# A change to a kernel

A Trainium2 kernel in raw Bass. Each change is traced through the code before it is run; then its result is given, and at the end why.

## The inputs

From the reference program:

~~~python
D_MODEL = 1024
BATCH = 1
SEQ = 512
DEPTH = 1
D_MIX = D_MODEL
D_HG = D_MIX // 2
HG_HEAD_DIM = 128
HG_HEADS = D_HG // HG_HEAD_DIM
D_RG = D_MIX - D_HG
RG_BLOCKS = 8
RG_BLOCK_DIM = D_RG // RG_BLOCKS
RG_CONV_W = 4
RG_CONV_LEFT = RG_CONV_W // 2
RG_C = 8.0
D_FF = 2816
CHUNK = 64
EPS = 1e-6
N_MOD = 9
IN_COLS = 5 * D_HG + 2 * D_RG
kernel_name = "hymba_hgrn2_rglru_macaron_adaln"
~~~

The reference program's inputs, by name, type and shape:

~~~text
x: float32 [1, 512, 1024]
c: float32 [1, 1024]
w_ada: float32 [1, 1024, 9216]
b_ada: float32 [1, 9216]
ffn1_norm: float32 [1, 1024]
ffn1_w1: float32 [1, 1024, 2816]
ffn1_w3: float32 [1, 1024, 2816]
ffn1_w2: float32 [1, 2816, 1024]
mix_norm: float32 [1, 1024]
w_in: float32 [1, 1024, 3584]
hg_lb_fwd: float32 [2, 512]
hg_lb_bwd: float32 [2, 512]
hg_out_norm: float32 [1, 128]
rg_conv_w: float32 [1, 4, 512]
rg_conv_b: float32 [1, 512]
rg_wa_fwd: float32 [1, 8, 64, 64]
rg_ba_fwd: float32 [1, 512]
rg_wx_fwd: float32 [1, 8, 64, 64]
rg_bx_fwd: float32 [1, 512]
rg_lam_fwd: float32 [1, 512]
rg_wa_bwd: float32 [1, 8, 64, 64]
rg_ba_bwd: float32 [1, 512]
rg_wx_bwd: float32 [1, 8, 64, 64]
rg_bx_bwd: float32 [1, 512]
rg_lam_bwd: float32 [1, 512]
w_out: float32 [1, 1024, 1024]
ffn2_norm: float32 [1, 1024]
ffn2_w1: float32 [1, 1024, 2816]
ffn2_w3: float32 [1, 1024, 2816]
ffn2_w2: float32 [1, 2816, 1024]
final_norm: float32 [1024]
~~~

## The kernel

This version passes the check below. Parts that the changes do not touch are left out, as marked.

~~~python
from contextlib import ExitStack
from itertools import islice
import numpy as np
import concourse.bass as bass
from concourse import mybir
F32 = mybir.dt.float32
F32R = mybir.dt.float32r
U8 = mybir.dt.uint8
ALU = mybir.AluOpType
ACT = mybir.ActivationFunctionType
P = 128
HALF = P // 2
T = 512
HT = T // 2
D = 1024
FF = 2816
KD = D // P
KF = FF // P
TC = T // P
HEADS = 4
RT = 4
N_MOD = 9
# ... lines 23 to 25 left out
PHASE = 128
# ... lines 27 to 30 left out
PLAIN = 4
# ... lines 32 to 40 left out
PAIRS = (KF - PLAIN) // 2
GROUPS = 2 * PAIRS
# ... lines 43 to 57 left out
DOWN_ROWS, MIX_ROWS = 40, 8
# ... lines 59 to 67 left out
def build(nc, xt, wu, ws, wada, c_rows, vecs_in, bd_in, consts_in, out):
    with ExitStack() as ctx:
# ... lines 70 to 78 left out
        def sem(name):
            return ctx.enter_context(nc.semaphore(name))
# ... lines 81 to 86 left out
        for name, group, wide, grouped, by in (("whi", "hi4", whiw, hi4w, 64), ("wlo", "lo4", wlow, lo4w, 192)):
            first = on_line(place[0], PHASE)
            grouped.append(at(group, [P, 2, UNIT + GAP], F32R, first + by)[0])
            place[0] = first
# ... lines 91 to 118 left out
        rows, _ = at("rows", [P, 2, T], F32, off)
# ... lines 120 to 129 left out
        uhi, ulo = (at(f"u{part}", [P, KD, T], F32R, arena + (PLAIN + KD * p) * T * 4)[0] for p, part in enumerate(("hi", "lo")))
# ... lines 131 to 134 left out
        sraw_a = (sraw_a0, raw[:].rearrange("p u (q n) -> p (u q) n", q=2))
# ... lines 136 to 170 left out
        masks, _ = at("masks", [P, 5, 32], U8, off)
        fine, _ = at("fine", [P, TC, 32], F32, off + 192)
        off += 7 * P
        resets, off = at("resets", [P, T], F32, off)
        osb, osq = tmp[:, 0, :], tmp[:, 1, :]
        sg, off = at("sg", [P, HEADS, T], F32, off)
        xc, off = at("xc", [P, RT, T], F32, off)
        rxp, off = at("rxp", [P, RT, T + 4], F32, off)
        hr, _ = at("hr", [P, RT, T], F32, off - RT * (T + 4) * 4)
        gg, _ = at("gg", [P, RT, T], F32, off)
        ra, off = at("ra", [P, RT, T], F32, off)
        on, _ = at("on", [P, HEADS, T], F32, off)
        rt, off = at("rt", [P, RT, T], F32, off)
        ri, off = at("ri", [P, RT, T], F32, off)
        mask_f = dif[:].rearrange("p a l t -> p (a l t)")[:, 0:5 * 32]
        a2 = tmp
        bd, off = at("bd", [P, 2, RT, P], F32, off)
        xsw, off = at("xsw", [P, 2, T], F32, off)
        psum = ctx.enter_context(nc.psum_tensor("psum", [P, 8, T], F32))
        bank = [psum[:, b, :] for b in range(8)]
        def modq(q):
            return bank[6][:, 4 + 4 * q:8 + 4 * q]
        def of_block(t, q):
            return t[:, 0:2 * KD].rearrange("p (m d) -> p m d", m=2)[:, :, 2 * q:2 * q + 2]
        def sums(n):
            return bank[(6, 7, 4, 7, 7)[n]][:, 0:TC]
        def rb(n):
            return bank[(7, 7, 5, 7, 7)[n]]
        def cols(hf):
            return slice(hf * HT, hf * HT + HT)
        def squares(n):
            return sq if n == 2 else sq2
        def half_sums(n, hf):
            return bank[6 + hf][:, 0:2]
        def half_rb(n, hf):
            return bank[6 + hf][:, 0:HT]
        def half_out(n, d, hf):
            return bank[(4, 5, 3, 4)[2 * hf + d - 6]][:, 0:HT]
        V_BANK = (2, 5, 3, 4)
        SQUARES_AT = (0, 8, 18, 26)
        ADDED_AT = (0, 4, 7, 13)
        USED_AT = (0, 3, 7, 8)
        SLOT2 = (0, 1, 2, 3, 2, 3, 1, 3)
        FREED2 = (0, 0, 0, 0, 1, 1, 2, 3)
        ROOTS_AT = (0, 1, 3, 4)
        X_AT = (0, 0, 10, 18)
        def x_at(n, d, hf=0):
            return X_AT[n] + d + 1 + 2 * hf
        def scaled(n, d):
            if n == 2 and d % 3 == 2:
                return csum[:, 0:T]
            return tmp[:, d % (3 if n == 2 else 2), :]
        def tile_at(n, d, hf):
            if n == 1:
                return KD + (d + 5 if d >= 4 else d + 1 + 4 * hf)
            return KD + 12 + d + 1
        vecs_loaded, mix_loaded = sem("vecs_loaded"), sem("mix_loaded")
        x_loaded = [sem(f"x_loaded{i}") for i in range(4)]
        first_loaded = [sem(f"first_loaded{i}") for i in range(4 * BLOCKS)]
        rows_done, rows_copied, rows_added = sem("rows_done"), sem("rows_copied"), sem("rows_added")
        block_summed, block_ready, cs32_zero = sem("block_summed"), sem("block_ready"), sem("cs32_zero")
        late_added = sem("late_added")
        extra_loaded = [sem(f"extra_loaded{i}") for i in range(2)]
        ada_loaded = [sem(f"ada_loaded{i}") for i in range(4)]
        raw_loaded = [sem(f"raw_loaded{i}") for i in range(2)]
        hi_done, lo_done, unit_used = sem("hi_done"), sem("lo_done"), sem("unit_used")
        ones_set, cs_done, small_done = sem("ones_set"), sem("cs_done"), sem("small_done")
        ada_added, mod_ready = sem("ada_added"), sem("mod_ready")
        cols_ready = sem("cols_ready")
        c_loaded, csr_loaded, csr_done = sem("c_loaded"), sem("csr_loaded"), sem("csr_done")
        sq_done, sq_added, sq_used = sem("sq_done"), sem("sq_added"), sem("sq_used")
        rms_done, rinv_done = sem("rms_done"), sem("rinv_done")
        rb_done, htmp_done = sem("rb_done"), sem("htmp_done")
        hhi_done, hlo_done = sem("hhi_done"), sem("hlo_done")
        zq_done, gelu_done = sem("zq_done"), sem("gelu_done")
# ... lines 246 to 253 stand in the diff
        h32_done, t32_done, fhi_done, flo_done = sem("h32_done"), sem("t32_done"), sem("fhi_done"), sem("flo_done")
        x_ready, out_ready, stored = sem("x_ready"), sem("out_ready"), sem("stored")
        masks_set = sem("masks_set")
        v_copied, z_evac, rxp_zero = sem("v_copied"), sem("z_evac"), sem("rxp_zero")
        conv_step, xc_ready = sem("conv_step"), sem("xc_ready")
        uhi_done, ulo_done = sem("uhi_done"), sem("ulo_done")
        sh_hi_done, sh_lo_done = sem("sh_hi_done"), sem("sh_lo_done")
        sh_copied, sh_added, first_scaled = sem("sh_copied"), sem("sh_added"), sem("first_scaled")
        rb_copied = sem("rb_copied")
        xsw_loaded = [sem(f"xsw_loaded{i}") for i in range(2)]
        gates_summed, gate_evac, tanh_done, a_done = sem("gates_summed"), sem("gate_evac"), sem("tanh_done"), sem("a_done")
        a2_done, one_a2, root_done = sem("a2_done"), sem("one_a2"), sem("root_done")
        rg_step, rg_scanned = sem("rg_step"), sem("rg_scanned")
        clamped, k_done, ln_done = sem("clamped"), sem("k_done"), sem("ln_done")
        cum_step, cum_ready, tot_ready, etot_done = sem("cum_step"), sem("cum_ready"), sem("tot_ready"), sem("etot_done")
        odd_done = sem("odd_done")
        dif_done, dec_done, qk_done, far_done = sem("dif_done"), sem("dec_done"), sem("qk_done"), sem("far_done")
        scored, blk_copied, blk_masked = sem("scored"), sem("blk_copied"), sem("blk_masked")
        pv_done, osb_done, osq_done, osum_done = sem("pv_done"), sem("osb_done"), sem("osq_done"), sem("osum_done")
        orms_done, orinv_done, orb_done = sem("orms_done"), sem("orinv_done"), sem("orb_done")
        on_step, on_done, yrg_done, yhi_done, y_ready = (sem("on_step"), sem("on_done"), sem("yrg_done"),
                                                         sem("yhi_done"), sem("y_ready"))
        def vec(name, i=0, n=1):
            return vecs[:, VEC[name] + i:VEC[name] + i + n]
        def mod(name, i=0, n=1):
            m = MODS.index(name) * KD + i
            return mods[:, m:m + n]
        SHIFT = ("sh1", "sh2", "sh3")
        STEPS = 4 + len(LEVELS)
        COARSE = (3, 4)
        W = 32
        PHASES, FINE = STEPS - 1, STEPS - 1 - COARSE[-1]
        STEPS_AT = ([[0], [1, 2]] + [[g + 1] for g in range(2, 10)],
                    [[0, 1], [2], [3, 4], [5, 6], [7], [8, 9], [10]])
        QG_COUNT = {z: 1 + sum(w in "qg" for w, _ in Z_UNITS[:m]) for m, z in enumerate(Z_UNITS) if z[0] in "qg"}
        Z_ACT_AT = ((0, 3, 5, 7, 8), (0, 3, 4, 6, 9), (0, 3, 5, 7, 9))
        Z_DVE_AT = ((2, 5, 5, 8, 10), (1, 4, 5, 8, 10), (1, 4, 5, 8, 10))
        def gate_bank(dr, ct):
            return 6 - 4 * (dr and ct % 2)
        def evac_wait(eng, h, s):
            if s <= COARSE[-1]:
                eng.wait_ge(blk_copied, 4 * h + min(s, 3) + 1)
            else:
                eng.wait_ge(blk_masked, (FINE + 1) * h + s - COARSE[-1])
        def quarter(j, s, q):
            if isinstance(j, int):
                return ws[8 * j + 4 * s + q]
            return ws[bass.ds(8 * j + (4 * s + q), 1)].rearrange("a p n -> p (a n)")
        def twice(ap):
            return ap.unsqueeze(1).broadcast_to([P, 2, T])
        def opens(j):
            return isinstance(j, int) and j % PAIRS == 0
        def pair(t, n, j):
            first = PLAIN - GROUPS * n
            if isinstance(j, int):
                return t[:, 2 * j + first:2 * j + first + 2, :].rearrange("p a t -> p (a t)")
            return t[:, bass.ds(2 * j + first, 2), :].rearrange("p a t -> p (a t)")
        def sum_bank(i, s):
            a = 4 - 4 * s
            b, half = ((a, 0), (a + 1, 0), (a + 1, 1), (a + 2, 0), (3, s), (a + 2, 1), (a, 0))[i]
            return bank[b][:, cols(half)]
        def three_banks(s):
            return psum[:, 5 - 4 * s:7 - 4 * s, :].rearrange("p b (h t) -> p (b h) t", h=2)
        h_left, h_right = h32[:, :, 0:HT], h32[:, :, HT:T]
        def tokens(i, k):
            if i in (B21, B12, B11):
                return tuple(t[:, k + (4 if i == B21 else 0), cols(i == B12)] for t in (hhi, hlo))
            return tuple(forms[:, i - 1, p, k * HT:(k + 1) * HT] for p in range(2))
        FORM_ORDER = ((T1, 0), (NT3, 3), (T2, 1), (NT4, 2))
        def phase(h, s):
            return PHASES * h + (s if s < 4 else s - 1)
        def score_bank(h, s):
            return bank[4 + phase(h, s) % 2]
        def phase_before(h, s, n):
            p = phase(h, s) - n
            return (p // PHASES, (0, 1, 2, 4, 5, 6, 7, 8, 9, 10)[p % PHASES]) if p >= 0 else None
        def decays(h, e):
            return psum[:, 2:4, :] if 0 < h < 3 and e % 2 else dec[:, e % 2]
        block = ctx.enter_context(nc.Block())
        @block.sync
        def _(sp_):
            sp_.dma_start(vecs[:], vecs_in).then_inc(vecs_loaded, 16)
            sp_.dma_start(ident[:], consts_in[:, 0:P]).then_inc(vecs_loaded, 16)
            for i in range(4):
                n = KD // 4
                sp_.dma_start(x[:, n * i:n * i + n, :], xt[n * P * i:n * P * i + n * P].rearrange("(d p) t -> p d t", p=P)
                              ).then_inc(x_loaded[i], 16)
            for q in range(BLOCKS):
                for i in range(4):
                    n = 4 * q + i
                    sp_.dma_start(early[:, q, 2 * i:2 * i + 2, :].rearrange("p k c -> p (k c)"), wada[n]
                                  ).then_inc(first_loaded[n], 16)
                if q < 2:
                    for u in range(2):
                        sp_.dma_start((raw, raw2)[q][:, u, :], wu[2 * q + u]
                                      ).then_inc((raw_loaded, extra_loaded)[q][u], 16)
                if q == LAST - 1:
                    sp_.dma_start(csr0[:], c_rows).then_inc(c_loaded, 16)
            def unit_pair(j):
                for s in range(2):
                    sp_.wait_ge(lo_done, 2 * j + (s - 1))
                    sp_.dma_start(raw[:, s, :], wu[bass.ds(2 * j + s, 1)].rearrange("a p n -> p (a n)")
# ... lines 356 to 364 stand in the diff
            for n in range(2):
                u_down = DOWN_AT[n]
                with sp_.Fori(2 if n == 0 else U_DOWN1 // 2 + 1, u_down // 2 - 1) as j:
                    unit_pair(j)
                if n == 0:
                    sp_.wait_ge(lo_done, 5)
                load_group(PAIRS * n, 0)
                with sp_.Fori(u_down // 2 - 1, u_down // 2) as j:
                    unit_pair(j)
                sp_.wait_ge(lo_done, u_down)
                load_group(PAIRS * n, 1)
                with sp_.Fori(PAIRS * n + 1, PAIRS * (n + 1)) as j:
                    for s in range(2):
                        load_group(j, s)
                sp_.wait_ge(slo_done, 4 * GROUPS * (n + 1) - 2)
                for u in (u_down, u_down + 1):
                    sp_.dma_start(raw[:, u % 2, :], wu[u]).then_inc(raw_loaded[u % 2], 16)
            with sp_.Fori(U_DOWN2 // 2 + 1, N_UNITS // 2) as j:
                unit_pair(j)
            for hf in range(2):
                for d in range(KD):
                    sp_.wait_ge(out_ready, KD * hf + d + 1)
                    sp_.dma_start(out[d * P:(d + 1) * P, cols(hf)], outt[:, d, cols(hf)]).then_inc(stored, 16)
            sp_.wait_ge(stored, 16 * 2 * KD)
        @block.gpsimd
        def _(pool):
            def add_third_squares():
                for i, (dst, src, behind) in enumerate(((slice(0, 2), slice(2, 4), 4), (0, 1, 4), (2, 3, 6), (0, 2, 6),
                                                        (0, 1, 7), (0, 3, 8))):
                    pool.wait_ge(sq_done, SQUARES_AT[2] + behind)
                    if i:
                        pool.wait_ge(sq_added, ADDED_AT[2] + i)
                    nc.gpsimd.tensor_tensor(sq[:, dst, :], sq[:, dst, :], sq[:, src, :], ALU.add).then_inc(sq_added, 1)
            def add_squares(n, part):
                sq = squares(n)
                if part == 0:
                    pool.wait_ge(sq_done, SQUARES_AT[n] + 4)
                    nc.gpsimd.tensor_tensor(sq[:, 0:2, :], sq[:, 0:2, :], sq[:, 2:4, :], ALU.add).then_inc(sq_added, 1)
                    pool.wait_ge(sq_added, ADDED_AT[n] + 1)
                    nc.gpsimd.tensor_tensor(sq[:, 0, :], sq[:, 0, :], sq[:, 1, :], ALU.add).then_inc(sq_added, 1)
# ... lines 405 to 433 stand in the diff
                pool.dma_start(ada[r % 4][:], wada[16 + r]).then_inc(ada_loaded[r % 4], 16)
            def down_rows(n):
                pool.wait_ge(slo_done, 4 * GROUPS * (n + 1))
                pool.dma_start(csr[:], c_rows).then_inc(csr_loaded, 16)
                first, behind = (0, DOWN_ROWS) if n == 0 else (DOWN_ROWS + MIX_ROWS, 8 * (N_MOD - 2))
                for r in range(first, behind):
                    if r == first + 2:
                        pool.wait_ge(prod_done, PRODUCTS * GROUPS * (n + 1))
                    load_row(r)
                    if r == 28:
                        add_squares(1, 0)
            up_sums(0)
            down_rows(0)
            add_squares(1, 1)
            pool.wait_ge(unit_used, U_MIX)
            pool.wait_ge(sq_used, USED_AT[2])
            pool.dma_start(bd[:], bd_in).then_inc(mix_loaded, 16)
            pool.dma_start(mask_f, consts_in[:, P + T:P + T + 5 * 32]).then_inc(mix_loaded, 16)
            pool.dma_start(resets[:], consts_in[:, P:P + T]).then_inc(mix_loaded, 16)
            def square_a(dr, ct):
                gi = RT * dr + ct
                pool.wait_ge(a_done, gi + 1)
                if gi >= 2:
                    pool.wait_ge(one_a2, gi - 1)
                nc.gpsimd.tensor_tensor(a2[:, ct % 2, :], ra[:, ct, :], ra[:, ct, :], ALU.mult).then_inc(a2_done, 1)
            for r in range(DOWN_ROWS, DOWN_ROWS + MIX_ROWS):
                load_row(r)
            for ct in range(RT):
                square_a(0, ct)
            for ct in range(RT):
                square_a(1, ct)
            add_third_squares()
            up_sums(1)
            down_rows(1)
            add_squares(3, 0)
            add_squares(3, 1)
        @block.scalar
        def _(act):
            def hi(j, slot):
                act.wait_ge(raw_loaded[slot], 16 if isinstance(j, int) and j == 0 else 16 * j)
                if not (isinstance(j, int) and j == 0):
                    act.wait_ge(unit_used, 2 * j + (slot - 1))
                nc.scalar.activation(whi[:, slot, :], raw[:, slot, :], ACT.Copy).then_inc(hi_done, 1)
            def hi_u(u):
                if u < N_UNITS:
                    hi(u // 2, u % 2)
            def square(n, d):
                act.wait_ge(x_ready, x_at(n, d))
                if n == 2 and d >= 4:
                    act.wait_ge(sq_added, ADDED_AT[n] + FREED2[d])
                else:
                    act.wait_ge(sq_used, USED_AT[n] + (d >= 4))
                slot = SLOT2[d] if n == 2 else d % 4
                nc.scalar.activation(squares(n)[:, slot, :], x[:, d, :], ACT.Square).then_inc(sq_done, 1)
            def u_upper(d):
                act.wait_ge(x_ready, x_at(2, d))
                nc.scalar.activation(uhi[:, d, :], x[:, d, :], ACT.Copy, scale=scale[:, 2 * KD + d:2 * KD + d + 1]
                                     ).then_inc(uhi_done, 1)
            def shift_upper():
                act.wait_ge(mod_ready, 5)
                nc.scalar.activation(sh_parts[:, :, 0], mod("sh3", 0, KD), ACT.Copy).then_inc(sh_hi_done, 1)
            def square_half(n, d, hf):
                act.wait_ge(x_ready, x_at(n, d, hf))
                nc.scalar.activation(squares(n)[:, d % 4, cols(hf)], x[:, d, cols(hf)], ACT.Square).then_inc(sq_done, 1)
            def root_half(n, hf):
                act.wait_ge(sq_used, USED_AT[n] + 3 + hf)
                nc.scalar.activation(rms[:, 2 * hf:2 * hf + 2], half_sums(n, hf), ACT.Sqrt, bias=epst[:],
                                     scale=1.0 / D).then_inc(rms_done, 1)
            def root(n):
                act.wait_ge(sq_used, USED_AT[n] + (1 if n == 2 else 3))
                nc.scalar.activation(rms[:], sums(n), ACT.Sqrt, bias=epst[:], scale=1.0 / D).then_inc(rms_done, 1)
            def first_square(d):
                act.wait_ge(x_loaded[d // 2], 16)
                nc.scalar.activation(sq0[:, d, :], x[:, d, :], ACT.Square).then_inc(sq_done, 1)
            def hi_extra(slot):
                act.wait_ge(extra_loaded[slot], 16)
                nc.scalar.activation(whi2[:, slot, :], raw2[:, slot, :], ACT.Copy).then_inc(hi_done, 1)
            def h_copy(n, d):
                nc.scalar.activation(h32[:, d, :], scaled(n, d), ACT.Identity, bias=mod(SHIFT[n], d)).then_inc(h32_done, 1)
            def first_h(d):
                act.wait_ge(block_ready, 2 * (d // 2) + 1)
                act.wait_ge(htmp_done, d + 1)
                nc.scalar.activation(hhi[:, d, :], tmp[:, d % 2, :], ACT.Identity, bias=mod("sh1", d)).then_inc(hhi_done, 1)
            def rows_copy(q):
                act.wait_ge(rows_done, 2 * q + 1)
                if q >= 2:
                    act.wait_ge(block_summed, q - 1)
                nc.scalar.activation(rows[:, q % 2, :], bank[4], ACT.Copy).then_inc(rows_copied, 1)
            def h_upper(n, d, hf=0):
                act.wait_ge(htmp_done, tile_at(n, d, hf))
                at_ = cols(hf) if n == 1 and d < 4 else slice(0, T)
                nc.scalar.activation(hhi[:, d, at_], scaled(n, d)[:, at_], ACT.Identity,
                                     bias=mod(SHIFT[n], d)).then_inc(hhi_done, 1)
            def turn(n, u):
                for d in (6, 7):
                    square_half(n, d, 0)
                root_half(n, 0)
                if n == 1:
                    hi_u(u)
                square_half(n, 6, 1)
                if n == 1:
                    for d in range(3):
                        h_upper(n, d, 0)
                square_half(n, 7, 1)
                if n == 1:
                    h_upper(n, 3, 0)
                    hi_u(u + 1)
                root_half(n, 1)
                if n == 1:
                    for d in range(KD):
                        h_upper(n, d, 1)
                        if d == 4:
                            hi_u(u + 2)
            def hi_second(slot):
                act.wait_ge(raw_loaded[slot], 32)
                act.wait_ge(unit_used, slot + 1)
                nc.scalar.activation(whi[:, slot, :], raw[:, slot, :], ACT.Copy).then_inc(hi_done, 1)
            def up_step(n, f, fp, i):
                j = (U_FFN1, U_FFN2)[n] // 2 + 2 * i + fp
                is_early = n == 0 and f < 2
                is_last = f == PLAIN - 1
                if n and f == 0:
                    act.wait_ge(first_scaled, 1)
                    act.wait_ge(sh_added, 1)
                    nc.scalar.activation(silu_of, silu_of, ACT.Silu, bias=sh_sum[:, 0:1]).then_inc(silu_done, 1)
                    hi(j + 2, 0)
                    act.wait_ge(gate_prod, PLAIN + 1)
                    nc.scalar.activation(ghi2[:, f, :], g32_of, ACT.Copy).then_inc(ghi_done, 1)
                    return
                if is_last or n and f == 1:
                    pass
                elif not is_early:
                    hi(j + 1, 0)
                elif f:
                    hi_second(0)
                act.wait_ge(unit_used, 2 * j + 1)
                if n or f:
                    act.wait_ge(gate_prod, f + PLAIN * n)
                nc.scalar.activation(silu_of, bank[fp], ACT.Silu).then_inc(silu_done, 1)
                if is_last:
                    group_upper(PAIRS * n, 0, 0)
                    group_upper(PAIRS * n, 0, 1)
                elif not is_early:
                    hi(j + 1, 1)
                elif f:
                    hi_second(1)
                act.wait_ge(gate_prod, f + (PLAIN * n + 1))
                nc.scalar.activation(ghi2[:, f, :], g32_of, ACT.Copy).then_inc(ghi_done, 1)
            def group_upper(j, s, part):
                if opens(j) and s == 0:
                    if part < 2:
                        act.wait_ge(unit_used, DOWN_AT[j // PAIRS] - 1 + part)
                else:
# ... lines 587 to 594 stand in the diff
                    src, dst = xs[:], hix[:, 0:2, :]
                else:
                    src, dst = sraw_b[s][:], hix[:, 2, :]
                nc.scalar.activation(dst, src, ACT.Copy).then_inc(shi_done, 1)
            def first_copy(j, s):
                act.wait_ge(prod_done, 14 * j + (7 * s + 1))
                if not opens(j):
                    act.wait_ge(evac_done, 8 * j + (4 * s - 7))
                nc.scalar.activation(p1c[:, s, :], sum_bank(0, s), ACT.Copy).then_inc(p1_copied, 1)
            def group_silu(j):
                act.wait_ge(prod_done, 14 * j + 7)
                if opens(j):
                    act.wait_ge(gate_prod, PLAIN * (j // PAIRS + 1))
                else:
                    act.wait_ge(g2_done, 2 * j)
                nc.scalar.activation(silu2[:, 0:HT], sum_bank(6, 0), ACT.Silu).then_inc(silu2_done, 1)
                act.wait_ge(evac_done, 8 * j + 4)
                nc.scalar.activation(silu2[:, HT:2 * T], csum[:, HT:2 * T], ACT.Silu).then_inc(silu2_done, 1)
            def g2_upper(n, i):
                j = PAIRS * n + i
                act.wait_ge(g2_done, 2 * j + 2)
                act.wait_ge(prod_done, PRODUCTS * (GROUPS * (n + 1) - 1) + min(i // 2 + 2, 5))
                nc.scalar.activation(pair(ghi2, n, j), pair(g2, n, j), ACT.Copy).then_inc(g2hi_done, 1)
            def form_upper(n, i):
                f, t = FORM_ORDER[i]
                act.wait_ge(t32_done, 4 * n + i + 1)
                nc.scalar.activation(forms[:, f - 1, 0, :], t32[:, t, :], ACT.Copy).then_inc(fhi_done, 1)
            def group_phase(j, s, last=False):
                first_copy(j, s)
                if last:
                    n = j // PAIRS
                    act.wait_ge(prod_done, PRODUCTS * (GROUPS * (n + 1) - 1) + 2)
                    hi_u(DOWN_AT[n])
                    act.wait_ge(prod_done, PRODUCTS * (GROUPS * (n + 1) - 1) + 4)
                    hi_u(DOWN_AT[n] + 1)
                    act.wait_ge(csr_loaded, 16 * (n + 1))
                    nc.scalar.activation(csr[:], csr[:], ACT.Silu).then_inc(csr_done, 1)
                    return
                for part in range(4):
                    group_upper(j + s, 1 - s, part)
                if s == 0:
                    group_silu(j)
            def ffn_up(n):
                j0 = PAIRS * n
                for f in range(PLAIN):
                    up_step(n, f, f % 2, f // 2)
                    if 0 < f < 3:
                        form_upper(n, 2 * f - 2)
                        form_upper(n, 2 * f - 1)
                group_upper(j0, 0, 2)
                group_upper(j0, 0, 3)
                nc.scalar.preload_act_table(ACT.Silu)
                group_phase(j0, 0)
                group_phase(j0, 1)
                with act.Fori(j0 + 1, j0 + PAIRS - 1) as j:
                    group_phase(j, 0)
                    group_phase(j, 1)
                group_phase(j0 + PAIRS - 1, 0)
                group_phase(j0 + PAIRS - 1, 1, last=True)
            def ffn_down(n):
                norm = (1, 3)[n]
                u0 = DOWN_AT[n]
                nc.scalar.preload_act_table(ACT.Sqrt)
                for half in range(2):
                    u = u0 + HALF_UNITS * half
                    if not half:
                        for i in range(HALF_UNITS):
                            if i < PAIRS:
                                g2_upper(n, i)
                            hi_u(u + 2 + i)
                        continue
                    hi_u(u + 2)
                    for d in range(4):
                        square(norm, d)
                    with act.Fori(0, PAIR_UNITS // 2) as i:
                        for s in range(2):
# ... lines 671 to 716 left out
            def z_post(m):
# ... lines 718 to 725 left out
                src = z_bank(m)
                if what == "rx":
                    nc.scalar.activation(rxp[:, i, 2:2 + T], src, ACT.Copy).then_inc(z_evac, 1)
                elif what == "g":
                    nc.scalar.activation(sg[:, i, :], src, ACT.Tanh, scale=0.5).then_inc(z_evac, 1)
                elif what == "gate":
                    act.wait_ge(rg_scanned, RT + i + 1)
                    nc.scalar.activation(gg[:, i, :], src, ACT.Copy).then_inc(z_evac, 1)
                else:
# ... lines 735 to 738 left out
                    nc.scalar.activation(w3[:, i % 2, slot, :], src, ACT.Tanh, scale=0.5).then_inc(z_evac, 1)
# ... lines 740 to 781 left out
            def decay(h, e):
                if 2 <= e < 8:
                    act.wait_ge(qk_done, 10 * h + e - 1)
                elif h:
# ... lines 786 to 792 left out
                elif e == 8:
                    act.wait_ge(scored, STEPS * h + 8)
                    nc.scalar.activation(qk[:, 0, :, 1:T:2], w3[:, h % 2, 1:3, 1:T:2], ACT.Copy, scale=-1.0).then_inc(odd_done, 1)
                elif e == 1:
# ... lines 797 to 811 left out
            def block_copy(h, s):
# ... lines 813 to 815 left out
                src = score_bank(h, s)
                if s == 0:
                    nc.scalar.activation(pt[:, 1:5:3, :], src[:, 0:256].rearrange("p (b t) -> p b t", b=2), ACT.Copy)
                    nc.scalar.activation(pt[:, 11:15:3, :], src[:, 256:512].rearrange("p (b t) -> p b t", b=2),
                                         ACT.Copy).then_inc(blk_copied, 1)
                else:
                    p4 = pt[:].rearrange("p (a b) t -> p a b t", a=TC)
                    dst = {1: p4[:, 0:2, 2:4, :], 2: p4[:, 2:4, 0:2, :], 3: pt[:, 0:16:5, :]}[s]
                    src = (src.rearrange("p (b t) -> p b t", b=4) if s == 3
                           else src.rearrange("p (a b t) -> p a b t", a=2, b=2))
                    nc.scalar.activation(dst, src, ACT.Copy).then_inc(blk_copied, 1)
# ... lines 827 to 842 left out
            def y_upper(k):
# ... lines 844 to 848 left out
                src = hr[:, k, :] if k < RT else on[:, k - RT, :]
                nc.scalar.activation(yhi[:, k, :], src, ACT.Copy).then_inc(yhi_done, 1)
# ... lines 851 to 872 left out
            for r in range(HEADS):
                first = zi[("q", r + 1)] if r < 3 else None
# ... lines 875 to 882 left out
                for g, steps in enumerate(STEPS_AT[r == 3]):
# ... lines 884 to 903 left out
                    for k in range(5):
                        if r < 3 and g == Z_ACT_AT[r][k]:
                            z_post(first + k)
# ... lines 907 to 957 left out
        def _(dve):
# ... lines 959 to 985 left out
            def rows_add(q):
                dve.wait_ge(rows_done, 2 * q + 2)
                dve.wait_ge(rows_copied, q + 1)
                nc.vector.tensor_tensor(rows[:, q % 2, :], rows[:, q % 2, :], bank[5], ALU.add).then_inc(rows_added, 1)
# ... lines 990 to 996 left out
            def block_columns(q):
                if q == LAST:
                    dve.wait_ge(late_added, 4)
                    src = modt[:, 0:4]
                else:
                    dve.wait_ge(block_summed, q + 1)
                    src = modq(q)
                nc.vector.tensor_tensor(of_block(mods, q), src.rearrange("p (m d) -> p m d", m=2),
# ... lines 1005 to 1032 left out
            def h_scaled(n, d, hf=0):
# ... lines 1034 to 1039 left out
                elif n != 2 and d >= 2:
# ... lines 1041 to 1045 left out
                elif d >= 4:
# ... lines 1047 to 1089 left out
            def up_step(n, f, fp, i):
# ... lines 1091 to 1110 left out
                if is_last:
                    group_lower(PAIRS * n, 0, 0)
                elif n and f == 1:
                    pass
                elif after_first:
# ... lines 1116 to 1121 left out
                if is_last:
                    group_lower(PAIRS * n, 0, 1)
                elif after_first:
# ... lines 1125 to 1127 left out
            def update(n, d, src):
# ... lines 1129 to 1133 left out
                nc.vector.scalar_tensor_tensor(x[:, d, :], src, gates[:, KD * n + d:KD * n + d + 1], x[:, d, :],
# ... lines 1135 to 1155 left out
            def ffn_down(n):
# ... lines 1157 to 1161 left out
                for i in range(HALF_UNITS):
                    if i < PAIRS:
                        g2_lower(n, i)
                    lo_u(u0 + 2 + i)
                    next_rows(2 if i < PAIRS else 3)
# ... lines 1167 to 1186 left out
            def group_lower(j, s, part):
                dve.wait_ge(shi_done, 8 * j + (4 * s + part + 1))
                if part == 1:
                    dve.wait_ge(xs_done, 4 * j + (2 * s + 1))
                if part < 2:
                    src, up, dst = sraw_a[s][:, 2 * part:2 * part + 2, :], hi4[:, part], lo4[:, part]
                elif part == 2:
                    src, up, dst = xs[:], hix[:, 0:2, :], lox[:, 0:2, :]
                else:
                    src, up, dst = sraw_b[s][:], hix[:, 2, :], lox[:, 2, :]
                nc.vector.tensor_tensor(dst, src, up, ALU.subtract).then_inc(slo_done, 1)
            def middle_sums(j, s):
                dve.wait_ge(prod_done, 14 * j + (7 * s + 5))
                dve.wait_ge(p1_copied, 2 * j + (s + 1))
                if not (opens(j) and s == 0):
# ... lines 1202 to 1206 left out
            def last_sums(j, s):
# ... lines 1208 to 1211 left out
                elif opens(j):
                    dve.wait_ge(glo_done, PLAIN * (j // PAIRS + 1))
# ... lines 1214 to 1227 left out
            def g2_lower(n, i):
                j = PAIRS * n + i
# ... lines 1230 to 1269 left out
            def ffn_up(n):
                j0 = PAIRS * n
# ... lines 1272 to 1280 left out
                group_lower(j0, 0, 2)
                group_lower(j0, 0, 3)
                group_phase(n, j0, 0)
                group_phase(n, j0, 1)
                with dve.Fori(j0 + 1, j0 + PAIRS - 1) as j:
                    group_phase(n, j, 0)
                    group_phase(n, j, 1)
                group_phase(n, j0 + PAIRS - 1, 0)
                group_phase(n, j0 + PAIRS - 1, 1, last=True)
# ... lines 1290 to 1363 left out
            def convolve(ct):
                dve.wait_ge(z_evac, ct + 1)
                dve.wait_ge(rxp_zero, 2)
                for j in range(4):
                    tap = vec("conv_w", 4 * j + ct)
                    src = rxp[:, ct, j:j + T]
                    if j == 0:
                        ins = nc.vector.tensor_scalar(xc[:, ct, :], src, tap, vec("conv_b", ct), ALU.mult, ALU.add)
                    else:
                        ins = nc.vector.scalar_tensor_tensor(xc[:, ct, :], src, tap, xc[:, ct, :], ALU.mult, ALU.add)
# ... lines 1374 to 1428 left out
            def differences(h, e):
                if e >= 4:
                    dve.wait_ge(dec_done, 8 * h + e - 1)
                elif h:
# ... lines 1433 to 1438 left out
            def decayed(h, e):
# ... lines 1440 to 1442 left out
                elif e in (2, 3):
                    dve.wait_ge(scored, STEPS * h + 3)
                elif e >= 4:
# ... lines 1446 to 1453 left out
                elif e < 8:
# ... lines 1455 to 1461 left out
                elif e == 8:
# ... lines 1463 to 1473 left out
            def mask_in_block(h, s):
# ... lines 1475 to 1477 left out
                src = score_bank(h, s)[:, 0:TC * W].rearrange("p (b t) -> p b t", b=TC)
                if s == COARSE[-1] + 1:
                    ins = nc.vector.tensor_copy(fine[:], src)
                else:
                    ins = nc.vector.copy_predicated(fine[:], masks[:, s - 6:s - 5, :].broadcast_to([P, TC, W]), src)
# ... lines 1483 to 1501 left out
            def y_lower(k):
                dve.wait_ge(yhi_done, k + 1)
                src = hr[:, k, :] if k < RT else on[:, k - RT, :]
                nc.vector.tensor_tensor(ylo[:, k, :], src, yhi[:, k, :], ALU.subtract).then_inc(y_ready, 1)
# ... lines 1506 to 1533 left out
            for r in range(HEADS):
                first = zi[("q", r + 1)] if r < 3 else None
# ... lines 1536 to 1541 left out
                for g, steps in enumerate(gaps):
# ... lines 1543 to 1549 left out
                    for k in range(5):
                        if r < 3 and g == Z_DVE_AT[r][k]:
                            z_post(first + k)
# ... lines 1553 to 1606 left out
                if r < 3:
                    far_scores(r + 1)
                    z_post(first + 4)
# ... lines 1610 to 1659 left out
        def _(pe):
# ... lines 1661 to 1665 left out
            def up_step(n, f, fp, i):
# ... lines 1667 to 1699 left out
                for s in range(2):
                    pe.wait_ge(lo_done, 2 * j + (s + 1))
                    if not (isinstance(f, int) and f < 2) or n:
# ... lines 1703 to 1706 left out
            def down_unit(n, half, slot, rhs, first, last, wait_for):
                wait_for()
                for t in range(2):
                    rhi, rlo = rhs(t)
                    for d in range(4):
                        ins = three(bank[(4, 0)[half] + d], slot, (4 * t + d) * P, rhi, rlo, first and t == 0,
                                    last and t == 1 and (half == 0 or d >= 2))
                ins.then_inc(unit_used, 1)
            def rhs_of(n, k):
                return lambda t: tuple(g[:, bass.ds(k + t, 1), :].rearrange("p a t -> p (a t)") for g in (ghi2, glo2))
            def product(j, s, i):
                first = opens(j)
                if i == 0:
                    if not first:
                        pe.wait_ge((silu2_done, g2_done)[s], 2 * j - 1)
                    elif s:
                        pe.wait_ge(gate_prod, PLAIN * (j // PAIRS + 1))
                    pe.wait_ge(slo_done, 8 * j + (4 * s + 1))
                if i == 1:
                    if not first:
                        pe.wait_ge(evac_done, 8 * j + (4 * s - 4))
                    elif s == 0:
                        pe.wait_ge(flo_done, 4 * (j // PAIRS + 1))
                if i in (2, 4, 6):
                    pe.wait_ge(slo_done, 8 * j + (4 * s + i // 2 + 1))
                if i == 4 and first and s == 0:
                    pe.wait_ge(gate_prod, PLAIN * (j // PAIRS + 1))
                elif i == 4:
# ... lines 1735 to 1746 left out
            def ffn_up(n):
# ... lines 1748 to 1753 left out
                both(PAIRS * n)
                with pe.Fori(PAIRS * n + 1, PAIRS * (n + 1)) as j:
                    both(j)
            def ffn_down(n):
                u0 = DOWN_AT[n]
                behind = PAIRS * (n + 1)
                for i in range(HALF_UNITS):
                    def wait_unit(i=i):
# ... lines 1762 to 1766 left out
                        if 2 * i >= PLAIN:
                            pe.wait_ge(g2lo_done, PAIRS * n + i - PLAIN // 2 + 1)
# ... lines 1769 to 1821 left out
            def norm_sums(n, part):
                if part == 0:
                    pe.wait_ge(x_ready, x_at(n, 3))
                    pe.wait_ge(x_part, n + 1)
                pe.wait_ge(sq_added, ADDED_AT[n] + 2 + part)
                for c in range(TC):
                    dst = half_sums(n, c // 2)[:, c % 2:c % 2 + 1]
                    ins = nc.tensor.matmul(dst, squares(n)[:, 0, c * P:(c + 1) * P], ones[:, 0:1],
                                           start=(part == 0 and c % 2 == 0), stop=False, skip_group_check=True)
# ... lines 1831 to 1869 left out
            def block_sums(q):
# ... lines 1871 to 1874 left out
                for c in range(4):
                    ins = nc.tensor.matmul(modq(q)[:, c:c + 1], rows[:, q % 2, c * P:(c + 1) * P], ones[:, 0:1], start=True,
# ... lines 1877 to 1926 left out
            def z_half(m, part, hf=0):
                u = U_MIX + m
                what, i = Z_UNITS[m]
                if part == 0:
                    pe.wait_ge(lo_done, u + 1)
                if what == "v":
                    k = 2 * i + part
                    pe.wait_ge(hlo_done, tile_at(1, k, hf))
                    a, b = (w[:, u % 2, part * T:(part + 1) * T] for w in (whi, wlo))
# ... lines 1936 to 1940 left out
                else:
                    if part == 0 and m >= 4:
# ... lines 1943 to 1945 left out
                    for k in range(4 * part, 4 * part + 4):
# ... lines 1947 to 1949 left out
                if part == 1 and (m >= 2 or hf):
# ... lines 1951 to 1954 left out
            def gate_sums(dr, ct):
# ... lines 1956 to 1963 left out
                for w in range(2):
                    for a in (0, HALF):
                        b = a if w == 0 else HALF - a
                        src = (xc[:, ct, :], xsw[:, gi % 2, :])[w]
                        ins = nc.tensor.matmul(bank[gate_bank(dr, ct) + w][b:b + HALF, :], bd[a:a + HALF, dr, ct, b:b + HALF],
                                               src[a:a + HALF, :], start=True, stop=True, tile_position=(a, b))
                ins.then_inc(gates_summed, 1)
            def scores(h, s):
# ... lines 1972 to 1974 left out
                elif before is None:
# ... lines 1976 to 1985 left out
                elif s == 1:
                    pe.wait_ge(far_done, h + 1)
                    pairs = [(k, q) for k in (far[:, 1, :], c(KF_, 1)) for q in (c(QF, 2), far[:, 0, :])]
                elif s == 2:
# ... lines 1990 to 2033 left out
            def out_blocks(first, behind):
                for n in range(first, behind):
# ... lines 2036 to 2055 left out
            for m, hf in ((1, 0), (0, 1), (1, 1)):
                for part in range(2):
                    z_half(m, part, hf)
# ... lines 2059 to 2062 left out
            for r in range(HEADS):
                first = zi[("q", r + 1)] if r < 3 else None
                for g, steps in enumerate(STEPS_AT[r == 3]):
                    if r < 3:
                        z_half(first + g // 2, g % 2)
                    elif g:
# ... lines 2069 to 2105 left out
def _quarters(w):
    b = w[:, PLAIN * P:].reshape(2, KD // 2, P, PAIRS, 2, P).transpose(3, 4, 0, 2, 1, 5).reshape(PAIRS, 2, 2, P, T)
# ... lines 2108 to 2110 left out
def layout(inputs):
# ... lines 2112 to 2126 left out
    ws = np.concatenate([np.stack([_quarters(i[f"ffn{n}_w1"][0]), _quarters(i[f"ffn{n}_w3"][0])], axis=1).reshape(4 * GROUPS, P, T)
# ... lines 2128 to 2131 left out
    rows = w.reshape(D, N_MOD, KD, P).transpose(1, 2, 3, 0)[order[2:]]
    late = w.reshape(D, N_MOD, KD, P).transpose(1, 2, 3, 0)[order[:2], 2 * LAST:]
    wada = np.concatenate([head[:LAST].reshape(4 * LAST, P, D), late.reshape(4, P, D), rows.reshape((N_MOD - 2) * KD, P, D)])
# ... lines 2135 to 2151 left out
    return {
        "xt": np.ascontiguousarray(i["x"][0].T), "wu": np.ascontiguousarray(np.concatenate(units)),
        "ws": np.ascontiguousarray(ws), "wada": np.ascontiguousarray(wada),
# ... lines 2155 to 2167 left out
~~~

## The check

Each version is built for the chip and then run in the instruction-level simulator with its race detector on. The run must end, and the outputs must be finite and agree with the reference within bounds. A version can fail by a data race, a semaphore race, a deadlock, NaN or inf, wrong values, a read of memory that it has not written, or a refusal by the build. The simulator fills memory that was never written with NaN and refuses most reads of bytes that still belong to an earlier tile.

## Change 1, to the kernel above

~~~diff
--- before.py
+++ after.py
@@ -246,8 +246,10 @@
         silu_done, gate_prod, ghi_done, glo_done = sem("silu_done"), sem("gate_prod"), sem("ghi_done"), sem("glo_done")
         half_done, x_part = sem("half_done"), sem("x_part")
         base_loaded = [sem(f"base_loaded{i}") for i in range(2)]
+        second_loaded = [sem(f"second_loaded{i}") for i in range(2)]
         third_loaded = [sem(f"third_loaded{i}") for i in range(2)]
         sum_loaded = [sem(f"sum_loaded{i}") for i in range(2)]
+        other_loaded = [sem(f"other_loaded{i}") for i in range(2)]
         xs_done, shi_done, slo_done, prod_done = sem("xs_done"), sem("shi_done"), sem("slo_done"), sem("prod_done")
         p1_copied, evac_done, silu2_done, g2_done = sem("p1_copied"), sem("evac_done"), sem("silu2_done"), sem("g2_done")
         g2hi_done, g2lo_done = sem("g2hi_done"), sem("g2lo_done")
@@ -356,9 +358,12 @@
                                   ).then_inc(raw_loaded[s], 16)
             def load_group(j, s):
                 if not opens(j):
+                    sp_.wait_ge(slo_done, 8 * j + (4 * s - 7))
+                sp_.dma_start(sraw_a[s][:, 1, :], quarter(j, s, 0)).then_inc(second_loaded[s], 16)
+                if not opens(j):
                     sp_.wait_ge(slo_done, 8 * j + (4 * s - 6))
-                for i in range(2):
-                    sp_.dma_start(sraw_a[s][:, 2 * i:2 * i + 2, :], twice(quarter(j, s, i))).then_inc(base_loaded[s], 16)
+                sp_.dma_start(sraw_a[s][:, 2:4, :], twice(quarter(j, s, 1))).then_inc(base_loaded[s], 16)
+                sp_.dma_start(sraw_a[s][:, 0, :], quarter(j, s, 0)).then_inc(base_loaded[s], 16)
                 if not opens(j):
                     sp_.wait_ge(slo_done, 8 * j + (4 * s - 4))
                 sp_.dma_start(sraw_b[s][:], quarter(j, s, 2)).then_inc(third_loaded[s], 16)
@@ -405,29 +410,43 @@
                 else:
                     pool.wait_ge(sq_done, SQUARES_AT[n] + 6)
                     nc.gpsimd.tensor_tensor(sq[:, 0, :], sq[:, 0, :], sq[:, 1, :], ALU.add).then_inc(sq_added, 1)
-            def add_fourth(j, s):
+            def add_to_second(j, s):
+                pool.wait_ge(second_loaded[s], 16 * j + 16)
+                pool.dma_start(sraw_a[s][:, 1, :], quarter(j, s, 3), accum_op=ALU.add).then_inc(sum_loaded[s], 16)
+            def add_to_third(j, s):
                 pool.wait_ge(base_loaded[s], 32 * j + 32)
-                pool.dma_start(sraw_a[s][:, 1:3, :], twice(quarter(j, s, 3)), accum_op=ALU.add
-                               ).then_inc(sum_loaded[s], 16)
-            def long_sums(j, s):
+                rows = ws.rearrange("a p n -> (a p) n")
+                first = (4 * s + 3) * P
+                src = rows[8 * P * j + first:8 * P * j + first + P] if isinstance(j, int) else rows[bass.ds(8 * P * j + first, P)]
+                pool.dma_start(sraw_a[s][:, 2, :], src, accum_op=ALU.add).then_inc(other_loaded[s], 16)
+            def first_sum(j, s):
                 if not (opens(j) and s == 0):
                     pool.wait_ge(slo_done, 8 * j + (4 * s - 1))
-                pool.wait_ge(sum_loaded[s], 16 * j + 16)
+                pool.wait_ge(other_loaded[s], 16 * j + 16)
                 nc.gpsimd.tensor_tensor(xs[:, 0, :], sraw_a[s][:, 2, :], sraw_a[s][:, 0, :], ALU.add).then_inc(xs_done, 1)
+            def second_sum(j, s):
                 pool.wait_ge(third_loaded[s], 16 * j + 16)
                 pool.wait_ge(xs_done, 4 * j + (2 * s + 1))
                 nc.gpsimd.tensor_tensor(xs[:, 1, :], xs[:, 0, :], sraw_b[s][:], ALU.add).then_inc(xs_done, 1)
             def up_sums(n):
                 j0 = PAIRS * n
-                add_fourth(j0, 0)
-                long_sums(j0, 0)
-                add_fourth(j0, 1)
+                add_to_second(j0, 0)
+                add_to_third(j0, 0)
+                add_to_second(j0, 1)
+                first_sum(j0, 0)
+                second_sum(j0, 0)
+                add_to_third(j0, 1)
                 with pool.Fori(j0, j0 + PAIRS - 1) as j:
-                    long_sums(j, 1)
-                    add_fourth(j + 1, 0)
-                    long_sums(j + 1, 0)
-                    add_fourth(j + 1, 1)
-                long_sums(j0 + PAIRS - 1, 1)
+                    add_to_second(j + 1, 0)
+                    first_sum(j, 1)
+                    second_sum(j, 1)
+                    add_to_third(j + 1, 0)
+                    add_to_second(j + 1, 1)
+                    first_sum(j + 1, 0)
+                    second_sum(j + 1, 0)
+                    add_to_third(j + 1, 1)
+                first_sum(j0 + PAIRS - 1, 1)
+                second_sum(j0 + PAIRS - 1, 1)
             def load_row(r):
                 if r % (DOWN_ROWS + MIX_ROWS) >= 4:
                     pool.wait_ge(ada_added, r - 3)
@@ -587,8 +606,12 @@
                     act.wait_ge(prod_done, 14 * j + (7 * s - (5, 3, 1, 0)[part]))
                 if part == 3:
                     act.wait_ge(third_loaded[s], 16 * j + 16)
+                if part == 0:
+                    act.wait_ge(sum_loaded[s], 16 * j + 16)
+                    act.wait_ge(base_loaded[s], 32 * j + 32)
+                elif part == 1:
+                    act.wait_ge(other_loaded[s], 16 * j + 16)
                 if part < 2:
-                    act.wait_ge(sum_loaded[s], 16 * j + 16)
                     src, dst = sraw_a[s][:, 2 * part:2 * part + 2, :], hi4[:, part]
                 elif part == 2:
                     act.wait_ge(xs_done, 4 * j + (2 * s + 2))
~~~

### Trace

1. The hunks, in order.
 - Semaphores: adds `second_loaded[0..1]` and `other_loaded[0..1]`.
 - `load_group` (SP): slot 1 of `sraw_a[s]` gets quarter 0 after a new wait, `slo_done >= 8j+4s-7`. After the old wait `-6`, slots 2:4 get quarter 1 twice and slot 0 gets quarter 0, both counted in `base_loaded[s]`.
 - `add_to_second` and `add_to_third` (Pool) replace `add_fourth`: one accumulating DMA each of quarter 3, into slot 1 (`sum_loaded`) and slot 2 (`other_loaded`).
 - `first_sum` and `second_sum` are the halves of `long_sums`. `up_sums` is reordered.
 - `group_upper` (ACT): part 0 waits for `sum_loaded` and `base_loaded`, part 1 for `other_loaded`.

2. Values. Before the change, slots 0:2 held q0, slots 2:4 held q1, and q3 went into slots 1:3, giving q0, q0+q3, q1+q3, q1. Now slot 1 = q0 then +q3, slots 2 and 3 = q1, slot 0 = q0, and slot 2 then gets +q3. The four results are the same. `rows[8 * P * j + first ...]` with `first = (4 * s + 3) * P` starts at row 128(8j+4s+3), which is block 8j+4s+3, the same block as `quarter(j, s, 3)`. For j=1, s=1 that is row 1024+896=1920, block 15, as wanted. The dynamic form takes P rows of T, so source and destination are both [128, 512].

3. Is slot 1 overwritten too early? `slo_done` counts four parts per group, so part p of (j-1,s) is 8j+4s-7+p. The value -7 is part 0, whose source is `sraw_a[s][:, 0:2, :]`. That subtract waits for `shi_done` of part 0, so ACT has read the slots too. `first_sum` reads only slots 2 and 0, so no reader of slot 1 remains. For j=1, s=0 the wait is 1, part 0 of (0,0).

4. Slot 0 is also read by Pool in `first_sum`. Its load waits for -6, part 1 of (j-1,s). `group_lower` part 1 has `dve.wait_ge(xs_done, 4 * j + (2 * s + 1))`, the count of that group's `first_sum`. Slots 2 and 3 are read by part 1, and slot 2 by the same sum. So the -6 wait covers every reader of all three.

5. Does an accumulate meet another write of its bytes? The Trainium skill's DMA page says that an accumulating DMA must wait for the earlier DMA's semaphore, as nothing holds the bytes between its read and its write. `add_to_second` waits `second_loaded[s] >= 16j+16`: one DMA of 16 per j, the full count. `add_to_third` waits `base_loaded[s] >= 32j+32`, the full count of both base DMAs. The two accumulates touch slots 1 and 2, disjoint bytes. Slots 2:4, slot 0 and slot 1 are likewise disjoint among the SP loads.

6. Can a later load fill a count early? For `second_loaded`, the load of j+1 needs part 0 of j, behind ACT's `sum_loaded` wait, behind Pool's `second_loaded` wait. For `base_loaded`, part 1 of j lies behind ACT's part-0 wait for 32j+32. For `other_loaded`, the accumulate of j+1 follows the base load of j+1, which follows part 1 of j, which waited 16j+16. For `sum_loaded` the chain is the same. No two generations are in flight on one semaphore. Pair numbers run on through the second FFN (j=9 with `PAIRS` = 9), matching 16j+16.

7. Readers. ACT part 0 reads slots 0:2: slot 1 by `sum_loaded`, slot 0 by `base_loaded`. Part 1 reads 2:4: slot 2 by `other_loaded`, slot 3 by the base wait ACT passed in part 0. Pool's `first_sum` reads slots 2 and 0: it waits `other_loaded`, and Pool itself waited for base in `add_to_third` earlier in its order. DVE is ordered through `shi_done`. Nothing reads a stale or half-loaded slot.

8. `xs` reuse: `first_sum` keeps `slo_done >= 8j+4s-1`, part 2 of the previous group, the reader of `xs`. `second_sum` writes `xs[:, 1]` later in Pool order and still waits for the first sum, which it reads.

9. Does the new Pool order deadlock in its opening? `add_to_second(j0, 1)` now precedes `first_sum(j0, 0)`, while DVE waits for that sum in `group_lower(PAIRS * n, 0, 1)`. The load it needs follows `sp_.wait_ge(lo_done, u_down)`. The four steps use eight units. ACT casts the last pair at f=2, and f=3 (`is_last`) casts no unit but does the group parts. DVE's matching lines are partly left out, but its printed structure is the same: `is_last` replaces the unit work by group parts. So the last `lo_done` comes before DVE reaches the wait for `xs_done`. The opening SP load has no `slo_done` wait. The order is acyclic.

10. Middle trip, j=3. `add_to_second(4,0)` needs `slo_done` 25 and SP past `load_group(3,1)`, whose last wait is 24. `first_sum(3,1)` needs 27 anyway. `second_sum(3,1)` needs the third load already issued. `add_to_third(4,0)` needs 26. `add_to_second(4,1)` needs SP past 28 and then 29, part 0 of (3,1); that part needs its slot-1 accumulate and base load, both earlier. `first_sum(4,0)` needs 31, which covers part 2 of (3,1) and hence the sums already made. `add_to_third(4,1)` needs 30. Each wait asks only for work enabled by Pool instructions already issued.

11. Ends of the loop. The first trip, j=0, does (1,0), (0,1), (1,1). The last, j=7, prepares (8,0) and (8,1). Then `first_sum` and `second_sum` of (8,1) follow, so every group is summed once. SP's reload of `raw` waits for 4·18-2=70, part 1 of (8,1), the last reader of that view, so no accumulate into it is pending. In the second pass `opens(9)` skips waits as before, and SP is past 70 with the intermediate unit work behind it.

12. Legality. Accumulating DMAs stay on GpSimd, as the Trainium skill's DMA page requires; the SP loads stay plain copies. The destinations are 128-partition SBUF slots. Four more semaphores are added; the printed names total 145, under the 256 on the core, of which some are reserved. The Pool loop holds two address forms, but each is a simple linear expression in j. No SBUF bytes are added.

13. Weighing. The riskiest new access is the early load of slot 1; it is closed by part 0 of `group_lower` behind `shi_done`, with no Pool reader there. The riskiest order is Pool's opening, closed by the last units being split before the first group's part 1. What remains is a builder limit on the dynamic `rows` address, or an unseen line. The forecast is that the version passes.

Verdict before the run: it passes the check (chance of passing: 85 in 100).

### Result

The version passed the check. It also gave the right result on a Trainium2 chip.

## Why change 1 passed

A near version deadlocked:

~~~text
DeadlockException: Deadlock detected!
simulate(): machine quiescent with 30 timeline(s) still parked — deadlock:
  core 0 I-2462: parked on SemWait { wait: SyncWait { sync_type: semaphore, id: 177, ant_name: Some("shi_done"), wait_mode: sem_ge_imm, wait_value: Some(9), wait_reg: None }, receive_overhead_ns: 7 }
  core 0 I-4649: parked on SemWait { wait: SyncWait { sync_type: semaphore, id: 178, ant_name: Some("slo_done"), wait_mode: sem_ge_reg, wait_value: None, wait_reg: Some("PE_tmp_4646") }, receive_overhead_ns: 29 }
[cut]
~~~

From that version to this one:

~~~diff
--- before.py
+++ after.py
@@ -416,5 +416,8 @@
             def add_to_third(j, s):
                 pool.wait_ge(base_loaded[s], 32 * j + 32)
-                pool.dma_start(sraw_a[s][:, 2, :], quarter(j, s, 3), accum_op=ALU.add).then_inc(other_loaded[s], 16)
+                rows = ws.rearrange("a p n -> (a p) n")
+                first = (4 * s + 3) * P
+                src = rows[8 * P * j + first:8 * P * j + first + P] if isinstance(j, int) else rows[bass.ds(8 * P * j + first, P)]
+                pool.dma_start(sraw_a[s][:, 2, :], src, accum_op=ALU.add).then_inc(other_loaded[s], 16)
             def first_sum(j, s):
                 if not (opens(j) and s == 0):
@@ -435,7 +438,9 @@
                 add_to_third(j0, 1)
                 with pool.Fori(j0, j0 + PAIRS - 1) as j:
+                    add_to_second(j + 1, 0)
                     first_sum(j, 1)
                     second_sum(j, 1)
                     add_to_third(j + 1, 0)
+                    add_to_second(j + 1, 1)
                     first_sum(j + 1, 0)
                     second_sum(j + 1, 0)
~~~

The riskiest place is the count that each load's semaphore must reach for every group. ACT's part 0 waits `sum_loaded[s]` at `16 * j + 16`, and the sole increment of `sum_loaded` stands in `add_to_second`. The opening of `up_sums` calls it for (0,0) and (0,1). Every later group of that pass depends on the loop's `add_to_second(j + 1, 0)` and `add_to_second(j + 1, 1)`.

The near version lacked those two calls. `sum_loaded[0]` then stays at 16 while ACT needs 32 for (1,0), so `shi_done` stops at 8, two groups of four parts. DVE's part 0 of (1,0) needs 8·1+0+1 = 9, the immediate in the message at I-2462. I-4649, a register wait on `slo_done`, is likely PE's `product` waiting for the same part; its value is not printed. The other change, the `rows` address, alters no count.

In this version each call needs only a load behind `slo_done >= 8j+4s-7`, whose part comes from the pair before, so the added Pool waits close no cycle. Data order holds because each accumulate waits for its load's full count, as the DMA page requires. The deciding rule, that every awaited count needs its increments, comes from the code; the message confirms it.

The trace in hindsight. The forecast was right. Steps 10 and 11 decided it: they followed the in-loop accumulates, both `add_to_second` calls among them, and found every group prepared once per pass. Recounted, 25, 26, 28, 29, 30 and 31 match the waits for j=3, 70 is part 1 of (8,1), and row 1920 is block 15. Step 9 rested partly on DVE lines that are left out and on unit constants not printed. The pass bears out step 9's opening order, which step 13 called the riskiest, and settles step 13's doubt about the dynamic `rows` address.

To carry over. When one accumulating DMA is split into two with separate semaphores, check that each new helper is called for every group in the opening and inside the loop, so that each reader's per-group count is reached.
